# A change to a kernel

A Trainium2 kernel in raw Bass. Each change is traced through the code before it is run; then its result is given, and at the end why.

## The inputs

From the reference program:

~~~python
D_MODEL = 2048
BATCH = 1
SEQ = 256
DEPTH = 1
DEC_BATCH = 8
DEC_SEQ = 8
PAST_LEN = 2048
PAGE_SIZE = 128
MIX_WIDTH = D_MODEL // 2
RWKV_HEAD_DIM = 64
RWKV_HEADS = MIX_WIDTH // RWKV_HEAD_DIM
DECAY_RANK = 64
AAA_RANK = 64
GATE_RANK = 128
SGU_CHUNK = 128
SGU_GROUPS = 8
SGU_GROUP_DIM = MIX_WIDTH // SGU_GROUPS
XATTN_HEADS = 4
XATTN_HEAD_DIM = MIX_WIDTH // XATTN_HEADS
MEM_LEN = 256
N_BRANCH = 3
D_FF = 11 * D_MODEL // 4
CONV_WIDTH = 3
RMS_EPS = 1e-6
LN_EPS = 1e-5
GN_EPS = 64e-5
N_SHIFT = 3 * MIX_WIDTH + DECAY_RANK + AAA_RANK + GATE_RANK
N_IN = N_SHIFT + 2 * MIX_WIDTH + MIX_WIDTH + N_BRANCH * D_MODEL
kernel_name = 'rwkv7_sgu_memxattn_gated_hybrid_step'
_drawn_inputs = setup_inputs
def setup_inputs(seed: int = 0) -> dict:
    key = jax.random.key(seed)
    ks = iter(jax.random.split(key, 48))
    f32 = jnp.float32
    L, D, W, F2 = DEPTH, D_MODEL, MIX_WIDTH, 2 * D_FF
    nrm = lambda shape, s: jax.random.normal(next(ks), shape, f32) * s
    gain = lambda shape: 1.0 + nrm(shape, 0.05)
    return {
        'x_prompt': nrm((BATCH, SEQ, D), 1.0),
        'x_sample': nrm((DEC_BATCH, DEC_SEQ, D), 1.0),
        'mem_prompt': nrm((BATCH, MEM_LEN, D), 1.0),
        'state_wkv': nrm((L, DEC_BATCH, RWKV_HEADS, RWKV_HEAD_DIM, RWKV_HEAD_DIM), 0.3),
        'state_shift': nrm((L, DEC_BATCH, N_SHIFT), 1.0),
        'cache_mem_k': nrm((L, DEC_BATCH, MEM_LEN, XATTN_HEADS, XATTN_HEAD_DIM), 1.0),
        'cache_mem_v': nrm((L, DEC_BATCH, MEM_LEN, XATTN_HEADS, XATTN_HEAD_DIM), 1.0),
        'state_ffn_conv': nrm((L, DEC_BATCH, CONV_WIDTH - 1, F2), 1.0),
        'g_pre_mix': gain((L, D)),
        'w_in': nrm((L, D, N_IN), D ** -0.5),
        'mu_shift': jax.random.uniform(next(ks), (L, N_SHIFT), f32),
        'w0': jax.random.uniform(next(ks), (L, W), f32, -5.0, -0.5),
        'w_decay': nrm((L, DECAY_RANK, W), DECAY_RANK ** -0.5),
        'a0': nrm((L, W), 0.5),
        'w_aaa': nrm((L, AAA_RANK, W), AAA_RANK ** -0.5),
        'w_gate': nrm((L, GATE_RANK, W), GATE_RANK ** -0.5),
        'k_k': 0.85 + nrm((L, W), 0.05),
        'k_a': gain((L, W)),
        'r_k': nrm((L, RWKV_HEADS, RWKV_HEAD_DIM), 0.1),
        'lnx_w': gain((L, W)),
        'lnx_b': nrm((L, W), 0.02),
        'sgu_g': gain((L, W)),
        'sgu_b': nrm((L, W), 0.02),
        'w_s': nrm((L, SGU_GROUPS, SGU_CHUNK, SGU_CHUNK), SGU_CHUNK ** -0.5),
        'b_s': 1.0 + nrm((L, SGU_GROUPS, SGU_CHUNK), 0.1),
        'g_mem': gain((L, D)),
        'w_mem_k': nrm((L, D, W), D ** -0.5),
        'w_mem_v': nrm((L, D, W), D ** -0.5),
        'w_branch': nrm((L, N_BRANCH, W, D), W ** -0.5),
        'w_out': nrm((L, D, D), D ** -0.5),
        'g_post_mix': gain((L, D)),
        'g_pre_ffn': gain((L, D)),
        'w_up': nrm((L, D, F2), D ** -0.5),
        'conv_w': nrm((L, CONV_WIDTH, F2), CONV_WIDTH ** -0.5),
        'conv_b': nrm((L, F2), 0.02),
        'w_down': nrm((L, D_FF, D), D_FF ** -0.5),
        'g_post_ffn': gain((L, D)),
    }
def setup_inputs(seed=0):
    import zlib
    import numpy as np
    out = dict(_drawn_inputs(seed))
    spreads = {}
    factors = {'lnx_b': 6.371, 'sgu_b': 2.835, 'conv_b': 3.433}
    for name, (base, spread) in spreads.items():
        noise = np.random.default_rng([zlib.crc32(name.encode()), seed]).standard_normal(out[name].shape)
        drawn = base * np.exp(spread * noise) if base else spread * noise
        out[name] = __import__('jax').numpy.asarray(drawn.astype(out[name].dtype))
    for name, factor in factors.items():
        out[name] = (out[name] * factor).astype(out[name].dtype)
    return out
~~~

## The kernel

This version passes the check below. Parts that the changes do not touch are left out, as marked.

~~~python
from contextlib import ExitStack, contextmanager
import concourse.bass as bass
from concourse import mybir
F32 = mybir.dt.float32
F32R = mybir.dt.float32r
ALU = mybir.AluOpType
ACT = mybir.ActivationFunctionType
AX_X = mybir.AxisListType.X
ds = bass.ds
P = 128
D = 2048
KD = D // P
TP, NB, TB = 256, 8, 8
TS = NB * TB
T = TP + TS
W = D // 2
KW = W // P
# ... lines 18 to 21 left out
CH = 64
NCK = TP // CH
NC = NCK + 1
XT_ = T + 24
# ... lines 26 to 48 left out
for _name, _n in PARAMS:
# ... lines 50 to 52 left out
class Prog:
# ... lines 54 to 59 left out
    def do(self, ins, name=None):
        name = name or self.own
        ins.then_inc(self.sem(name), 1)
        self.n[name] = self.n.get(name, 0) + 1
        self.eng.wait_ge(self.sem(name), self.value(name))
    @contextmanager
    def loop(self, start, end, per):
        with self.eng.Fori(start, end) as i:
            first = {m: self.n.get(m, 0) for m in per}
            self.k, self.i = dict(per), i
            for m in per:
                self.n[m] = first[m] - per[m] * start
            before = dict(self.n)
            yield i
            got = {m: self.n[m] - before.get(m, 0) for m in self.n if self.n[m] != before.get(m, 0)}
            assert got == {m: v for m, v in per.items() if v}, (got, per)
        self.k = {}
        for m in per:
            self.n[m] = first[m] + per[m] * (end - start)
def hybrid_step(nc, A, O):
    ctx = ExitStack()
    with ctx:
        sems = {}
        def S(name):
            if name not in sems:
                sems[name] = ctx.enter_context(nc.semaphore(name))
            return sems[name]
# ... lines 87 to 98 left out
        qr = sb("q", [P, KW * XT_])
# ... lines 100 to 113 left out
        bank = [ctx.enter_context(nc.psum_tensor(f"bank{i}", [P, 512], F32)) for i in range(8)]
# ... lines 115 to 121 left out
        def c5(ap):
            return ap.rearrange("p (c t) -> p c t", c=NC)
# ... lines 124 to 153 left out
        def hi_unit(act, c, k=0, i=0, pk=None):
# ... lines 155 to 158 left out
            act.activation(hi[c % NS][:, :], raw[c % 2][:, :], ACT.Copy).then_inc(S("hi_done"), 1)
# ... lines 160 to 173 left out
        def pe_group_steps(pe, u, t, xh, xl, units, uk=0, tk=0, i=0, chunks=None):
# ... lines 175 to 206 left out
        m_id = sb("m_id", [P, CH])
# ... lines 208 to 251 left out
        def sp_memory(sp):
            for k in range(2):
                sp.dma_start(mem_tok[k], A["mem_prompt"][128 * k:128 * k + 128, :]).then_inc(S("mem_in"), 16)
        def sp_parameters_and_x(sp):
# ... lines 256 to 268 left out
            for k in range(2):
                sp.dma_start(x_tok[k], A["x_prompt"][128 * k:128 * k + 128, :]).then_inc(S("x_in"), 16)
            sp.dma_start(x_tok[2], A["x_sample"]).then_inc(S("x_in"), 16)
# ... lines 272 to 345 left out
        def mem_pe(pe):
            pe.wait_ge(S("mem_lo"), 8)
            for u in range(16):
# ... lines 349 to 357 left out
                for tt in range(2):
                    t = 2 * g + tt
                    if u % 4 == 0:
                        bank_free(pe, t)
                    for k in range(4):
                        kk, r = 4 * (u % 4) + k, slice(128 * tt, 128 * tt + 128)
# ... lines 364 to 367 left out
        def mem_act(act, aa):
            for u in range(16):
# ... lines 370 to 376 left out
                if u % 4 == 3:
                    for t in range(2 * (u // 4), 2 * (u // 4) + 2):
# ... lines 379 to 383 left out
                        act.activation(mkv_stage[t % 4], bank[t % 4][:, :], ACT.Copy).then_inc(S(f"tile_out{t % 4}"), 1)
# ... lines 385 to 387 left out
        def mem_dve(dve, vv):
# ... lines 389 to 391 left out
            for u in range(16):
                lo_unit(dve, u + 2)
                if u == 3:
                    dve.wait_ge(S("sum_x"), 1)
                    vv.do(dve.tensor_scalar(ss[:, 2:5], ss[:, 2:5], 1.0 / D, RMS_EPS, ALU.mult, ALU.add), "ms_ready")
                elif u == 4:
# ... lines 398 to 400 left out
                elif u == 5:
                    norm_x(1)
                    norm_x(2)
                elif 7 <= u < 15:
# ... lines 405 to 407 left out
        def mem_pool(pool):
            for t in range(8):
                pool.wait_ge(S(f"tile_out{t % 4}"), t // 4 + 1)
                g, tt = t // 2, t % 2
                dst = O["mem_k"] if g < 2 else O["mem_v"]
                pool.dma_start(dst[128 * tt:128 * tt + 128, 512 * (g % 2):512 * (g % 2) + 512], mkv_stage[t % 4])\
                    .then_inc(S(f"mem_stored{t % 4}"), 16)
        def split_x_act(act, aa):
            act.wait_ge(S("x_g"), KD)
            tile_ready(act, 15)
            for c in range(4):
                aa.do(act.activation(ah[:, 4 * c:4 * c + 4, :], mix[:, 4 * c:4 * c + 4, :], ACT.Copy), "xn_hi")
# ... lines 420 to 430 left out
        ATT_P = [(f"ps{n}", f"pp{n}", f"po{n}") for n in range(8)]
# ... lines 432 to 442 left out
        ORDER_RW.append("ps0")
        for n in range(8):
            ORDER_RW += ([f"ps{n + 1}"] if n < 7 else []) + [f"pp{n}", f"po{n}"]
        ORDER_RW += ["wz", "wq"]
        AT_STEP, _n = {}, 0
        for name in ORDER_RW:
            _n += STEPS_RW.get(name, 0)
            AT_STEP[name] = _n
        ALL_W = 8 * UNITS_W
        assert AT_STEP["kt0"] >= 66 and _n <= ALL_W, (AT_STEP, ALL_W)
        class Beside:
            def __init__(self, lag, unit, group):
                self.n, self.lag, self.unit, self.group = 0, lag, unit, group
            def due(self, step):
                while self.n < UNITS_W and 8 * (self.n + 1) + self.lag <= step:
# ... lines 458 to 461 left out
            def before(self, name):
                self.due(AT_STEP[name])
        def beside_act(act):
            def unit(n):
                hi_unit(act, U_W + n + 2)
            def group(g):
                for c in range(2):
                    b = (T_W + 2 * g + c) % 4
                    tile_ready(act, U_W + 2 * g + 1, part=c + 1)
                    if g < 4:
                        act.activation(q[:, 2 * g + c, 0:T], bank[b][:, 0:T], ACT.Copy).then_inc(S(f"tile_out{b}"), 1)
# ... lines 473 to 476 left out
                    act.activation(rw[:, k, 0:TP], bank[b][:, 0:TP], ACT.Copy, scale=keep_mu[:, k:k + 1])
                    act.activation(s8[:, :, 1:TB], p8[:, :, 1:TB], ACT.Copy, scale=keep_mu[:, k:k + 1])
                    act.activation(last_t.rearrange("p (s k) -> p s k", s=NB + 1)[:, :, k],
                                   bank[b][:, TP - 1:T].rearrange("p (s t) -> p s t", t=1)[:, 0:65:8, 0], ACT.Copy)\
                       .then_inc(S("rw_part"), 1)
            return Beside(1, unit, group)
        def beside_dve(dve):
            def unit(n):
                lo_unit(dve, U_W + n + 2)
            def group(g):
                for c in range(2) if g >= 4 else ():
# ... lines 488 to 490 left out
                    dve.scalar_tensor_tensor(out=rw[:, k, 1:TP], in0=bank[b][:, 0:TP - 1], scalar=mu, in1=rw[:, k, 1:TP],
                                             op0=ALU.mult, op1=ALU.add)
                    s8 = rw[:, k, TP:T].rearrange("p (b t) -> p b t", b=NB)
                    p8 = bank[b][:, TP:T].rearrange("p (b t) -> p b t", b=NB)
                    dve.scalar_tensor_tensor(out=s8[:, :, 1:TB], in0=p8[:, :, 0:TB - 1], scalar=mu, in1=s8[:, :, 1:TB],
                                             op0=ALU.mult, op1=ALU.add)
                    dve.scalar_tensor_tensor(out=s8[:, :, 0], in0=p8[:, :, 0], scalar=keep_mu[:, k:k + 1], in1=s8[:, :, 0],
                                             op0=ALU.mult, op1=ALU.add).then_inc(S(f"tile_out{b}"), 1)
            return Beside(2, unit, group)
        wa_in, sg = qr[:, 0:T], qr[:, T:2 * T]
        s0t = qr[:, 896:1408].rearrange("p (b v) -> p b v", b=NB)
        alm = qr[:, 1408:1920].rearrange("p (b t) -> p b t", b=NB)
        st_ = [qr[:, 1920 + 64 * c:1984 + 64 * c] for c in range(NCK)]
        zc = wk[:, 0:2 * T]
        zc3 = zc.rearrange("p (c k) -> p c k", c=NC)
        v_, alp, be, ka, rh, t_x, t_ad, t_bd, t_bo, t_rt, t_bk, ka_t, t_ck, bon = [wslot(n) for n in range(2, 16)]
        v_t, t_a2, t_b2, alp_t = v_, t_x, be, t_bo
# ... lines 508 to 514 left out
        sq = qr[:, 2316:2636]
        wlr = qr[:, 640:896]
        pend_p, pend_s = qr[:, 2176:2180], qr[:, 2180:2188]
        sp_out = qr[0:64, 2188:2316]
        s_out = zz[0:64, 640:1664]
        s0raw = zz[64:128, 640:1664]
        RING = (4, 5, 7)
        PR = {}
        for _n in ["A", "bonus", "B", "beT", "Cb", "A2", "B2", "Bk", "vT", "RT1", "B4", "Ck", "kaT", "RT2", "s0t",
                   "Q", "QT", "Z0", "Z0s", "Q2", "QT2", "XB", "Z1", "QT4", "alT", "Z2", "z", "za", "ssq", "Z3", "X4", "G",
# ... lines 525 to 535 stand in the diff
        def shift_pool(pool):
            pool.wait_ge(S("shift_stage"), 2)
            pool.dma_start(O["shift_p"], sh_stage[0:KSH, 0:128]).then_inc(S("shift_stored"), 16)
            pool.dma_start(O["shift_s"][0:102, :], sh_stage[KSH:128, 0:128]).then_inc(S("shift_stored"), 16)
            pool.dma_start(O["shift_s"][102:208, :], sh_stage[0:106, 128:256]).then_inc(S("shift_stored"), 16)
        def wkv_pool(pool, pp):
            def load_low(j):
                n = slice(128 * j, 128 * j + 128)
                pool.dma_start(wlr[0:64, 0:128], A["w_decay"][:, n]).then_inc(S("pair_in"), 16)
                pool.dma_start(wlr[64:128, 0:128], A["w_aaa"][:, n]).then_inc(S("pair_in"), 16)
            def load_state(j):
                for h in range(2):
                    dst = s0raw.rearrange("v (b h k) -> v b h k", b=NB, h=2)[:, :, h, :]
                    pool.dma_start(dst, A["state_wkv"][:, 2 * j + h].rearrange("b v k -> v b k")).then_inc(S("pair_in"), 16)
            def load_gate(j):
                pool.dma_start(wlr[:, 128:256], A["w_gate"][:, 128 * j:128 * j + 128]).then_inc(S("gate_in"), 16)
# ... lines 552 to 556 left out
            pool.wait_ge(S("at_ps"), at_base(NB) + 24 - 3)
            pp.do(pool.memset(mixf, 0.0), "mix_zero")
            for j in range(KW):
                pool.wait_ge(S("wkv_ps"), PS0 + NPR * j + PR["A"] + 1)
                load_low(min(j + 1, KW - 1))
                pool.wait_ge(S("wkv_ps"), PS0 + NPR * j + PR["s0t"] + 1)
                load_state(min(j + 1, KW - 1))
# ... lines 564 to 570 stand in the diff
                pool.dma_start(O["wkv_p"][2 * j:2 * j + 2].rearrange("h v k -> v h k"),
                               sp_out.rearrange("v (h k) -> v h k", h=2)).then_inc(S("state_stored"), 16)
                if j + 1 < KW:
                    pool.wait_ge(S("wkv_ps"), PS0 + NPR * (j + 1))
                    load_gate(j + 1)
                if j == 3:
                    pool.wait_ge(S("parts"), parts_of(U_BR[1] - 1))
                    for n, dst in enumerate((bh, bl)):
                        pool.dma_start(dst[:, :, :].rearrange("p k t -> p (k t)"), A["sgu_parts"][n]).then_inc(S("sgu_back"), 16)
        def row_(tile):
            return rw[:, slice(tile, tile + 1) if isinstance(tile, int) else ds(tile, 1), 0:T].rearrange("p k t -> p (k t)")
        def prepare_kk(dve, vv, j):
            vv.do(dve.tensor_scalar(kkv, row_(j + 8), pcol("k_k", j), None, ALU.mult))
            vv.do(dve.tensor_tensor(sq, kkv, kkv, ALU.mult), "kk_sq")
        def prepare_logs(dve, vv, j):
            dve.wait_ge(S("low_out"), 2 * j + 2)
            vv.do(dve.tensor_scalar(ldx, ldx, -0.5 * C_DECAY, -0.5 * C_DECAY, ALU.mult, ALU.add))
            vv.do(dve.tensor_tensor_scan(cum, m_sc[:, :], ldx, 0.0, ALU.mult, ALU.add))
            vv.do(dve.tensor_tensor(ldx, cum, ldx, ALU.subtract), "logs")
            vv.do(dve.tensor_scalar(av, av, 0.5, 0.5, ALU.mult, ALU.add))
        def prepare_k(dve, vv, j, first=False):
            tmp = t_bd if first else row_(j + 15)
            vv.do(dve.tensor_scalar(tmp, av, -1.0, pcol("k_a", j), ALU.add, ALU.mult))
            vv.do(dve.scalar_tensor_tensor(out=row_(j + 8), in0=tmp, scalar=1.0, in1=row_(j + 8), op0=ALU.add, op1=ALU.mult))
        def prepare_norm(dve, vv, j):
            dve.wait_ge(S("kk_root"), j + 1)
# ... lines 597 to 599 left out
        def prepare_al(dve, vv, j):
            dve.wait_ge(S("exps"), 3 * (j + 1))
            vv.do(dve.scalar_tensor_tensor(out=alp, in0=kkv, scalar=-1.0, in1=ldx, op0=ALU.mult, op1=ALU.mult))
            vv.do(dve.tensor_copy(alm_own, alp[:, TP:T].rearrange("p (b t) -> p b t", b=NB)))
        def prepare_ops(dve, vv, j):
            vv.do(dve.tensor_tensor(ka, row_(j + 8), cum, ALU.mult))
            vv.do(dve.tensor_tensor(be, av, cum, ALU.mult))
            vv.do(dve.tensor_tensor(rh, row_(j), pt, ALU.mult), "ops_ready")
        def prepare_rest(dve, vv, j):
            vv.do(dve.scalar_tensor_tensor(out=rk, in0=row_(j), scalar=pcol("r_k", j), in1=row_(j + 8), op0=ALU.mult,
# ... lines 610 to 612 left out
        alm_own = qr[:, 1408:1408 + 72 * NB].rearrange("p (b t) -> p b t", b=NB)[:, :, 0:TB]
        def wkv_start_dve(dve, vv, beside):
# ... lines 615 to 619 left out
            vv.do(dve.memset(st_[0], 0.0), "ring_out")
# ... lines 621 to 623 left out
            beside.before("wq")
            dve.wait_ge(S("wkv_ps"), 3)
            vv.do(dve.tensor_scalar(sq, pbank("ssq")[:, 0:T], 1e-24, None, ALU.max), "ring_out")
            prepare_logs(dve, vv, 0)
            beside.due(AT_STEP["wq"] + 8)
            prepare_k(dve, vv, 0, True)
            beside.due(AT_STEP["wq"] + 12)
            prepare_norm(dve, vv, 0)
            prepare_al(dve, vv, 0)
            beside.due(AT_STEP["wq"] + 20)
            prepare_ops(dve, vv, 0)
            prepare_rest(dve, vv, 0)
            beside.due(10 ** 6)
# ... lines 637 to 645 stand in the diff
        def wkv_dve(dve, vv, n):
            u = U_BR[n]
# ... lines 648 to 654 stand in the diff
                            for c in range(2):
                                add_branch(dve, vv, n, j // 3, c, i)
                        units[0] += 1
                def ps(name):
                    dve.wait_ge(S("wkv_ps"), PS0 + NPR * i + PR[name] + 1)
                def tt(o, a, b, op, sem=None):
                    vv.do(dve.tensor_tensor(o, a, b, op), sem)
                def masked(o, name, m, sem="ring_out"):
                    ps(name)
                    m = m[:, :, :] if len(m.shape) == 3 else bmid(m[:, :], NC)
                    tt(c5(o), c5(pbank(name)[:, 0:T]), m, ALU.mult, sem)
                def plain(o, name, n=T):
                    ps(name)
                    vv.do(dve.tensor_copy(o[:, 0:n], pbank(name)[:, 0:n]), "ring_out")
                def plus(o, name, n=T):
                    ps(name)
                    tt(o[:, 0:n], o[:, 0:n], pbank(name)[:, 0:n], ALU.add, "ring_out")
                def c3(ap):
                    return ap.rearrange("p (c t) -> p c t", t=CH)
                masked(t_ad, "A", m_ad)
                ps("bonus")
# ... lines 676 to 733 stand in the diff
                tt(sam, sam, bc(pend_s, HD), ALU.mult, "ring_out")
# ... lines 735 to 760 stand in the diff
                vv.do(dve.tensor_scalar(ym, ym, pcol("lnx_w", i), pcol("lnx_b", i), ALU.mult, ALU.add))
# ... lines 762 to 768 stand in the diff
                 "sam_ready": 1, "y_out": 1, "ym_sq": 1, "gated_out": 1, "gate_free": 4}
        def shift_act(act, aa):
            act.wait_ge(S("last_ps"), 1)
            aa.do(act.activation(sh_stage[:, 0:128], bank[4][:, 0:128], ACT.Copy), "shift_stage")
            aa.do(act.activation(sh_stage[0:106, 128:256], bank[4][0:106, 128:256], ACT.Copy), "shift_stage")
        def prepare_act(act, aa, j, ps=None, beside=None):
# ... lines 775 to 780 stand in the diff
            aa.do(act.activation(ldx, pbank("z")[:, 0:T], ACT.Tanh, scale=0.5,
                                 bias=half_b[:, ds(j, 1) if ps else slice(0, 1)]), "low_out")
            if ps:
                ps("za")
            else:
                act.wait_ge(S("wkv_ps"), 2)
            aa.do(act.activation(av, pbank("za")[:, 0:T], ACT.Tanh, scale=0.5,
                                 bias=half_b[:, ds(j + 8, 1) if ps else slice(8, 9)]), "low_out")
            act.wait_ge(S("logs"), j + 1)
            aa.do(act.activation(pt, cum, ACT.Exp), "exps")
            aa.do(act.activation(cum, cum, ACT.Exp, scale=-1.0), "exps")
            aa.do(act.activation(ldx, ldx, ACT.Exp), "exps")
            if beside:
                beside.due(AT_STEP["wq"] + 12)
            if ps:
                act.wait_ge(S("ring_out"), OUT0 + N_OUT * (j - 1) + OUT["ssq"] + 1)
            else:
                act.wait_ge(S("ring_out"), 2)
            aa.do(act.activation(sq, sq, ACT.Sqrt), "kk_root")
# ... lines 800 to 810 stand in the diff
                        branch_act_unit(act, units[0], i)
                        units[0] += 1
                def ps(name):
# ... lines 814 to 823 stand in the diff
            pe.transpose(bank[4][0:106, 128:256], last_t[:, 128:234], ident[:, :]).then_inc(S("last_ps"), 1)
        def wkv_start_pe(pe, steps):
            def products(n):
                for _ in range(n):
                    next(steps, None)
            products(STEPS_RW["wz"])
            pe.wait_ge(S("low_ready"), 1)
            pe.wait_ge(S("pair_in"), 64)
            for h, name in enumerate(("z", "za")):
                r = slice(64 * h, 64 * h + 64)
                pe.matmul(pbank(name)[:, 0:T], wlr[r, 0:128], wa_in[r, :], start=True, stop=True).then_inc(S("wkv_ps"), 1)
            products(STEPS_RW["wq"])
            pe.wait_ge(S("kk_sq"), 1)
            pe.matmul(pbank("ssq")[:, 0:T], blk[:, :], sq, start=True, stop=True).then_inc(S("wkv_ps"), 1)
            products(ALL_W)
            pe.wait_ge(S("low_out"), 2)
        def wkv_pe(pe, n):
            u, t = U_BR[n], T_BR[n]
            with pe.Fori(4 * n, 4 * n + 4) as i:
                done = [0]
                def stream():
                    for g in range(2):
                        cu, ct = u - 24 * n + 3 * g, t - 32 * n + 4 * g
                        yield from pe_group_steps(pe, cu, ct, ah, al_, 2, 6, 8, i)
                        if n == 0:
                            pe.wait_ge(S("heads_lo"), 4)
                        else:
                            pe.wait_ge(S("sgu_back"), 32)
                        yield from pe_group_steps(pe, cu + 2, ct + 2, bh, bl, 1, 6, 8, i)
                steps = stream()
                def wait(name, value):
                    value = pe.to_reg(value)
                    pe.wait_ge(S("low_ready"), 1)
                    pe.wait_ge(S(name), value)
                def begin(name, *needs):
                    p = PR[name]
                    assert p == done[0], name
                    for _ in range(STEPS.get(p, 0) - (Y_STEPS if name == "mean" else 0)):
# ... lines 862 to 876 stand in the diff
                    done[0] += 1
                def heads(out, pairs, start=True, stop=True, **kw):
                    for h in range(2):
                        r = slice(64 * h, 64 * h + 64)
                        for n, (a, b) in enumerate(pairs):
                            last = pe.matmul(out[r, :], a[r, :], b[r, :], start=start and n == 0,
                                             stop=stop and n == len(pairs) - 1, **kw)
                    return last
                def each(name, a, b, needs=(), n=NC):
                    o = begin(name, *needs)
# ... lines 887 to 890 left out
                def turned(name, src, chunks=range(NC)):
                    o = begin(name)
                    for n, c in enumerate(chunks):
                        for h in range(2):
                            r = slice(64 * h, 64 * h + 64)
                            last = pe.matmul(o[r, 64 * n:64 * n + 64], src[r, 64 * c:64 * c + 64], m_id[r, :], start=True, stop=True)
# ... lines 897 to 903 left out
                def apply(name, factor, chunks, *needs):
                    o = begin(name, *needs)
# ... lines 906 to 908 left out
                o = begin("A")
                wait("ops_ready", i + 1)
                for c in range(NC):
# ... lines 912 to 914 left out
                o = begin("bonus")
                wait("rk_ready", i + 1)
                end(pe.matmul(o[:, 0:T], blk[:, :], rk, start=True, stop=True))
                each("B", be, alp)
                turned("beT", be)
                each("Cb", be, rh)
                each("A2", t_bd, t_ad, ("Cb",))
                each("B2", t_ad, t_bd)
                each("Bk", ka, alp)
                wait("v_copied", i + 1)
                turned("vT", v_)
                each("RT1", t_b2, t_rt, ("B2",))
                each("B4", t_a2, t_b2)
                each("Ck", ka, rh)
                turned("kaT", ka)
                each("RT2", t_bd, t_rt, ("B4",))
                o = begin("s0t")
# ... lines 932 to 934 left out
                each("Q", t_rt, t_bo, ("RT2",), NCK)
                each("QT", t_bo, t_rt, (), NCK)
                apply("Z0", t_rt, range(NCK))
                apply("Z0s", t_rt, range(NCK, NC))
                each("Q2", t_b2, t_a2, ("QT",), NCK)
                each("QT2", t_a2, t_b2, (), NCK)
                each("XB", t_bk, v_t)
                apply("Z1", t_b2, range(NCK), "Z0s")
                each("QT4", t_ad, t_bd, ("QT2",), NCK)
                turned("alT", alp, range(1, NCK))
                apply("Z2", t_bd, range(NCK), "Z1")
                o = begin("z")
                wait("pair_in", 64 * i + 128)
                end(pe.matmul(o[:, 0:T], wlr[0:64, 0:128], wa_in[0:64, :], start=True, stop=True))
                o = begin("za")
                end(pe.matmul(o[:, 0:T], wlr[64:128, 0:128], wa_in[64:128, :], start=True, stop=True))
                o = begin("ssq")
                wait("kk_sq", i + 2)
                end(pe.matmul(o[:, 0:T], blk[:, :], sq, start=True, stop=True))
                apply("Z3", t_rt, range(NCK), "Z2")
                o = begin("X4", "s0t")
                end(heads(o[:, 0:64], [(alm[:, b, :], s0t[:, b, :]) for b in range(NB)]))
                o = begin("G", "Z3")
                for c in range(1, NCK):
                    last = heads(ch(o, c - 1), [(ch(alp_t, c - 1), zb(c))])
                end(last)
                def state(c):
                    o = begin(f"S{c}", f"S{c - 1}" if c else "G")
                    end(heads(o[:, 0:64], [(zb(c), ch(t_x, c)), (ch(ka_t, c), ch(v_t, c))] + ([(ch(step_, c - 1), st_[c - 1])] if c else [])))
# ... lines 964 to 966 left out
                o = begin("S4")
                wait("sam_ready", i + 1)
                end(heads(o[:, :], [(zb(NCK), sam.rearrange("p b v -> p (b v)")), (ch(ka_t, NCK), vtm.rearrange("p b v -> p (b v)"))]))
                state(3)
                o = begin("X", "S2")
# ... lines 972 to 974 left out
                for _ in range(Y_STEPS):
                    next(steps, None)
                wait("ring_out", OUT0 + N_OUT * i + 1 + OUT["X"])
                wait("gated_out", i + 1)
                for c in range(NC):
                    terms = [(ch(t_x, c), zcb(c)), (ch(v_t, c), ch(t_ck, c))]
                    if 0 < c < NCK:
                        terms.append((st_[c - 1], ch(rh, c)))
                    heads(ch(bank[6], c), terms, stop=c < NCK, skip_group_check=c == NCK)
                for b in range(NB):
                    w = slice(TP + 8 * b, TP + 8 * b + 8)
                    last = heads(bank[6][:, w], [(s0t[:, b, :], rh[:, w])], start=False, stop=b == NB - 1, skip_group_check=True)
                last.then_inc(S("y_ps"), 1)
                o = begin("mean")
                wait("y_out", i + 1)
                end(pe.matmul(o[:, 0:T], blk[:, :], y_, start=True, stop=True))
                for m in range(2):
                    o = begin(f"tr{m}", "S4")
# ... lines 993 to 995 left out
                o = begin("trp", "S3")
                end(pe.transpose(o[0:64, 0:128], st_[3], ident[:, :]))
                o = begin("var")
                wait("ym_sq", i + 1)
                end(pe.matmul(o[:, 0:T], blk[:, :], ysq, start=True, stop=True))
                o = begin("g")
                wait("gate_in", 16 * i + 16)
# ... lines 1003 to 1006 left out
        def guv_pe(pe):
            def loop(a, b):
                with pe.Fori(a, b) as i:
                    for g in range(2):
                        pe_group(pe, U_GUQ + 2 * g, T_GUQ + 2 * g, ah, al_, 2, 4, 4, i, None if g else "xn_lo")
            loop(0, 3)
            pe.wait_ge(S("v_sum"), 1)
            pe.matmul(bank[4][:, 0:T], ones[:, :], v_mu, start=True, stop=True).then_inc(S("sgu_ps"), 1)
            loop(3, 4)
        def guv_act(act, aa):
            def group(k, g, dst, at, i):
                for h in range(2):
                    hi_unit(act, U_GUQ + 2 * g + 2 + h, k, i)
                for c in range(2):
                    t = T_GUQ + 2 * g + c
                    tile_ready(act, U_GUQ + 2 * g + 1, 2 * k, i, c + 1)
                    o = dst[:, ds(4 * i + at + 2 * g + c, 1), 0:T].rearrange("p k t -> p (k t)")
# ... lines 1024 to 1035 left out
        def guv_dve(dve, vv):
# ... lines 1037 to 1042 left out
            vv.do(dve.tensor_reduce(v_mu, gv.rearrange("p k t -> p t k"), AX_X, ALU.add), "v_sum")
# ... lines 1044 to 1047 left out
            vv.do(dve.tensor_tensor(gv, gv, bmid(v_mu, KW), ALU.add), "v_centred")
            for u in range(U_GUQ + 12, U_GUQ + 16):
                if u == U_GUQ + 14:
                    dve.wait_ge(S("v_squares"), 1)
                    vv.do(dve.tensor_reduce(v_rs, sq_v.rearrange("p (k t) -> p t k", k=KW), AX_X, ALU.add), "v_sum")
# ... lines 1053 to 1060 left out
        def sgu_pool(pool):
            pool.wait_ge(S("xn_lo"), 4)
            pool.dma_start(ws_raw, A["w_s"].rearrange("g t s -> t g s")).then_inc(S("ws_in"), 16)
# ... lines 1064 to 1170 left out
        def attn_pool(pool):
            def load(b, dst, cache, mem, sem):
                src = A[cache][b].rearrange("(m p) h d -> p m (h d)", p=P) if b < NB else O[mem].rearrange("(m p) c -> p m c", p=P)
                pool.dma_start(dst, src).then_inc(S(sem), 16)
# ... lines 1175 to 1187 left out
            for n, src in enumerate((bh, bl)):
                pool.dma_start(A["sgu_parts"][n], src[:, :, :].rearrange("p k t -> p (k t)")).then_inc(S("sgu_away"), 16)
# ... lines 1190 to 1250 left out
        def attn_act(act, aa, beside):
# ... lines 1252 to 1255 left out
            def exps(n):
# ... lines 1257 to 1398 left out
        def add_branch(dve, vv, n, g, c, i):
# ... lines 1400 to 1404 left out
            dve.scalar_tensor_tensor(out=gate, in0=gate, scalar=1.0, in1=bank[tb % 4][:, 0:T],
                                     op0=ALU.add, op1=ALU.mult).then_inc(S(f"tile_out{tb % 4}"), 1)
# ... lines 1407 to 1436 left out
        def add_squares_dve(dve, n, k=0, i=0):
            dve.wait_ge(S("tile_squares"), lin(n + 1, k, i))
            dve.wait_ge(S("squares_added"), lin(n + (4 if n >= KD else 2), k, i))
            dve.tensor_tensor(red, red, gs[:, n % 2, :], ALU.add).then_inc(S("squares_added"), 1)
        def start_squares_dve(dve, before):
            for n in range(2):
                dve.memset(red, 0.0).then_inc(S("squares_added"), 1)
                dve.wait_ge(S("squares_added"), before + n + 1)
# ... lines 1445 to 1448 left out
        def out_act(act, aa):
# ... lines 1450 to 1453 left out
            with act.Fori(0, 4) as i:
                for g in range(2):
                    for h in range(2):
                        hi_unit(act, U_OUT + 2 * g + 2 + h, 4, i)
                    for c in range(2):
# ... lines 1459 to 1461 left out
                        act.activation(mo[:, ds(4 * i + 2 * g + c, 1), :].rearrange("p k t -> p (k t)"),
                                       bank[t % 4][:, 0:T], ACT.Copy).then_inc(S(f"tile_out{t % 4}"), 1)
# ... lines 1464 to 1478 left out
        def rms_squares_act(act, aa, src, sq, ready=None):
# ... lines 1480 to 1509 left out
        def res_pool(pool, pp):
            pool.wait_ge(S("bl_ready"), 2)
            for k in range(2):
                pool.dma_start(x2_tok[k], A["x_prompt"][128 * k:128 * k + 128, :]).then_inc(S("x2_in"), 16)
            pool.dma_start(x2_tok[2], A["x_sample"]).then_inc(S("x2_in"), 16)
# ... lines 1515 to 1582 left out
        def down_pe(pe, u, t, k=0, i=0, c=0):
            pe.wait_ge(S("ff_lo"), lin(c, 2 if k else 0, i))
            for g in range(4):
                pe.wait_ge(S("lo_done"), lin(u + g + 1, 12 if k else 0, i))
                s = (u + g) % NS
                for c4 in range(4):
                    tt = t + 4 * g + c4
# ... lines 1590 to 1603 left out
        def ffn_act(act, aa):
            def rows(u, t, q, g, k=0, i=0):
                tk, pk = (24, 32) if k else (0, 0)
                for c in range(2):
# ... lines 1608 to 1612 left out
                    act.activation(smp_c(ext)[:, l, :, 2:2 + TB], bank[b][:, TP:T].rearrange("p (b t) -> p b t", b=NB),
                                   ACT.Copy).then_inc(S(f"tile_out{b}"), 1)
# ... lines 1615 to 1653 left out
        def ffn_dve(dve, vv):
            def conv(t, q, k=0, i=0):
                l, half = q % 4, q // 4 % 2
                dst = cval if half else cgate
# ... lines 1658 to 1684 left out
            def down(u, t, g, k=0, i=0):
                for c in range(4):
                    tt = t + 4 * g + c
# ... lines 1688 to 1690 left out
                    dve.tensor_tensor(f, f, bank[b][:, 0:T], ALU.add).then_inc(S(f"tile_out{b}"), 1)
                    dve.wait_ge(S(f"tile_out{b}"), lin(tt // 4 + 1, 6 if k else 0, i))
# ... lines 1693 to 1944 left out
~~~

## The check

Each version is built for the chip and then run in the instruction-level simulator with its race detector on. The run must end, and the outputs must be finite and agree with the reference within bounds. A version can fail by a data race, a semaphore race, a deadlock, NaN or inf, wrong values, a read of memory that it has not written, or a refusal by the build. The simulator fills memory that was never written with NaN and refuses most reads of bytes that still belong to an earlier tile.

## Change 1, to the kernel above

~~~diff
--- before.py
+++ after.py
@@ -525,12 +525,14 @@
                    "S0", "S1", "S2", "S4", "S3", "X", "mean", "tr0", "tr1", "trp", "var", "g"]:
             PR[_n] = len(PR)
         NPR = len(PR)
-        OUT = {}
+        OUT, OUT_A = {}, {}
         for _n in PR:
-            if _n not in ("z", "za", "g"):
+            if _n in ("vT", "kaT", "s0t", "alT", "tr0", "tr1", "trp"):
+                OUT_A[_n] = len(OUT_A)
+            elif _n not in ("z", "za", "g"):
                 OUT[_n] = len(OUT)
-        N_OUT = len(OUT)
-        PS0, OUT0 = 3, 2
+        N_OUT, N_OUT_A = len(OUT), len(OUT_A)
+        PS0, OUT0, OUT0_A = 3, 2, 1
         def pbank(name):
             return bank[6] if name == "g" else bank[RING[PR[name] % 3]]
         def shift_pool(pool):
@@ -564,7 +566,7 @@
                 if j:
                     pool.wait_ge(S("state_stored"), 48 * j)
                 pp.do(pool.memset(rwr[:, KSH * T + 250:KSH * T + 251], 0.0), "state_free")
-                pool.wait_ge(S("ring_out"), OUT0 + N_OUT * j + OUT["trp"] + 1)
+                pool.wait_ge(S("turned_out"), OUT0_A + N_OUT_A * (j + 1))
                 for h in range(2):
                     src = s_out.rearrange("v (b h k) -> v b h k", b=NB, h=2)[:, :, h, :]
                     pool.dma_start(O["wkv_s"][:, 2 * j + h].rearrange("b v k -> v b k"), src).then_inc(S("state_stored"), 16)
@@ -637,9 +639,9 @@
             for t in range(4):
                 dve.wait_ge(S(f"tile_out{t}"), 14 if t >= 2 else 15)
             dve.wait_ge(S("mix_zero"), 1)
-        STEPS = {"A": 2, "bonus": 1, "A2": 2, "RT1": 3, "Ck": 2, "RT2": 2, "s0t": 1, "Q": 3, "Q2": 2, "XB": 1, "Z1": 2, "alT": 1, "Z2": 2,
-                 "z": 1, "Z3": 3, "G": 2, "S0": 2, "S1": 2, "S3": 1, "X": 1, "mean": 5, "tr0": 1, "tr1": 1, "var": 3, "g": 2}
-        Y_STEPS = 2
+        STEPS = {"A": 7, "beT": 2, "A2": 1, "RT1": 2, "Ck": 1, "RT2": 2, "s0t": 1, "Q": 2, "Q2": 2, "XB": 1, "Z1": 2, "alT": 1,
+                 "Z2": 2, "z": 1, "Z3": 2, "G": 2, "S0": 2, "S1": 2, "S2": 2, "S4": 1, "S3": 1, "X": 2, "mean": 7}
+        Y_STEPS = 3
         STEPS = {PR[_n]: v for _n, v in STEPS.items()}
         assert sum(STEPS.values()) == 48, sum(STEPS.values())
         UNIT_END = [next(p for p in range(NPR) if sum(STEPS.get(x, 0) for x in range(p + 1)) >= 8 * (j + 1)) for j in range(6)]
@@ -648,7 +650,7 @@
             with vv.loop(4 * n, 4 * n + 4, PER_V) as i:
                 units = [0]
                 def stream(p):
-                    while units[0] < 6 and UNIT_END[units[0]] <= p:
+                    while units[0] < 6 and UNIT_END[units[0]] < p:
                         j = units[0]
                         lo_unit(dve, u - 24 * n + j + 2, 6, i)
                         if j % 3 == 2:
@@ -676,58 +678,53 @@
                 tt(bon, pbank("bonus")[:, 0:T], row_(i + 16), ALU.mult, "ring_out")
                 masked(t_bd, "B", m_bd, None)
                 tt(c5(t_bo)[:, 0:NCK], c5(pbank("B")[:, 0:T])[:, 0:NCK], bmid(m_bo[:, :], NCK), ALU.mult, "ring_out")
-                tt(c5(t_rt), c5(t_ad), bmid(m_id[:, :], NC), ALU.add)
                 ps("beT")
                 vv.do(dve.tensor_copy(zc3[:, :, 0:64], c5(pbank("beT")[:, 0:T])), "ring_out")
                 ps("Cb")
                 tt(zc3[:, :, 64:128], c5(pbank("Cb")[:, 0:T]), m_in[:, :, :], ALU.mult, "ring_out")
+                tt(c5(t_rt), c5(t_ad), bmid(m_id[:, :], NC), ALU.add)
                 plain(t_a2, "A2")
                 plain(t_b2, "B2")
-                stream(PR["B2"])
                 masked(t_bk, "Bk", m_st)
-                plain(v_t, "vT")
+                stream(PR["RT1"])
                 plus(t_rt, "RT1")
                 plain(t_bd, "B4")
-                stream(PR["B4"])
                 masked(t_ck, "Ck", m_in)
-                plain(ka_t, "kaT")
+                stream(PR["RT2"])
                 plus(t_rt, "RT2")
-                stream(PR["RT2"])
-                ps("s0t")
-                vv.do(dve.tensor_copy(qr[:, 896:1408], pbank("s0t")[:, :]), "ring_out")
                 prepare_kk(dve, vv, i + 1)
                 plain(t_a2, "Q", TP)
                 plain(t_b2, "QT", TP)
                 plain(zc, "Z0", 512)
                 ps("Z0s")
                 vv.do(dve.tensor_copy(zc[:, 512:640], pbank("Z0s")[:, 0:128]), "ring_out")
-                stream(PR["Z0s"])
+                stream(PR["Q2"])
                 plain(t_ad, "Q2", TP)
                 plain(t_bd, "QT2", TP)
                 plain(t_x, "XB")
                 plus(zc, "Z1", 512)
-                stream(PR["Z1"])
                 plain(t_rt, "QT4", TP)
-                plain(alp_t, "alT", 192)
+                stream(PR["Z2"])
                 plus(zc, "Z2", 512)
-                stream(PR["Z2"])
                 ps("ssq")
                 vv.do(dve.tensor_scalar(sq, pbank("ssq")[:, 0:T], 1e-24, None, ALU.max), "ring_out")
+                stream(PR["Z3"])
                 plus(zc, "Z3", 512)
                 prepare_logs(dve, vv, i + 1)
                 ps("X4")
                 tt(t_x[:, TP:T], t_x[:, TP:T], pbank("X4")[:, 0:64], ALU.add, "ring_out")
                 ps("G")
                 tt(c3(step_), c3(pbank("G")[:, 0:192]), bmid(m_id[:, :], NCK - 1), ALU.add, "ring_out")
+                dve.wait_ge(S("turned_out"), OUT0_A + N_OUT_A * i + OUT_A["s0t"] + 1)
                 tt(sam, bmid(t_x[:, TP:T], NB), bc(m_e8[:, :], HD), ALU.mult)
                 tt(vtm, bmid(v_t[:, TP:T], NB), bc(m_e8[:, :], HD), ALU.mult, "sam_ready")
-                stream(PR["G"])
                 def state(c):
                     ps(f"S{c}")
                     vv.do(dve.tensor_scalar(st_[c], pbank(f"S{c}")[:, 0:64], pend_p[:, c:c + 1], None, ALU.mult), "ring_out")
                 state(0)
+                prepare_k(dve, vv, i + 1)
                 state(1)
-                prepare_k(dve, vv, i + 1)
+                stream(PR["S2"])
                 state(2)
                 ps("S4")
                 tt(sam, pbank("S4")[:, :].rearrange("p (b v) -> p b v", b=NB), s0t, ALU.add)
@@ -735,26 +732,20 @@
                 state(3)
                 ps("X")
                 tt(t_x[:, 64:TP], t_x[:, 64:TP], pbank("X")[:, 0:192], ALU.add, "ring_out")
+                stream(PR["X"])
                 prepare_norm(dve, vv, i + 1)
-                stream(PR["X"])
+                prepare_al(dve, vv, i + 1)
                 dve.wait_ge(S("y_ps"), i + 1)
                 vv.do(dve.tensor_copy(y_, bank[6][:, 0:T]), "y_out")
-                prepare_al(dve, vv, i + 1)
                 ps("mean")
                 vv.do(dve.scalar_tensor_tensor(out=ym, in0=pbank("mean")[:, 0:T], scalar=-1.0 / HD, in1=y_,
                                                op0=ALU.mult, op1=ALU.add), "ring_out")
                 tt(ysq, ym, ym, ALU.mult, "ym_sq")
-                dve.wait_ge(S("state_free"), i + 1)
-                for m in range(2):
-                    ps(f"tr{m}")
-                    vv.do(dve.tensor_copy(s_out[:, 512 * m:512 * m + 512], pbank(f"tr{m}")[0:64, :]), "ring_out")
-                ps("trp")
-                vv.do(dve.tensor_copy(sp_out, pbank("trp")[0:64, 0:128]), "ring_out")
                 prepare_ops(dve, vv, i + 1)
                 ps("var")
                 vv.do(dve.tensor_scalar(ysq, pbank("var")[:, 0:T], 1.0 / HD, GN_EPS, ALU.mult, ALU.add), "ring_out")
-                stream(PR["var"])
                 prepare_rest(dve, vv, i + 1)
+                stream(NPR)
                 dve.wait_ge(S("gn_sqrt"), i + 1)
                 vv.do(dve.reciprocal(ysq, ysq))
                 tt(ym, ym, ysq, ALU.mult)
@@ -762,7 +753,6 @@
                 tt(ym, ym, bon, ALU.add)
                 ps("g")
                 tt(row_(i), ym, bank[6][:, 0:T], ALU.mult, "gated_out")
-                stream(NPR)
         def bmid(ap, n):
             return ap.rearrange("p (o t) -> p o t", o=1).broadcast_to([ap.shape[0], n, ap.shape[1]])
         PER_V = {"dve": 23, "kk_sq": 1, "logs": 1, "ring_out": N_OUT, "rk_ready": 1, "ops_ready": 1,
@@ -775,6 +765,10 @@
             if beside:
                 beside.before("wq")
             if ps:
+                i = j - 1
+                for name, dst, n in (("vT", v_t, T), ("kaT", ka_t, T), ("s0t", qr[:, 896:1408], 512), ("alT", alp_t, 192)):
+                    ps(name)
+                    aa.do(act.activation(dst[:, 0:n], pbank(name)[:, 0:n], ACT.Copy), "turned_out")
                 ps("z")
             else:
                 act.wait_ge(S("wkv_ps"), 1)
@@ -800,11 +794,19 @@
             if beside:
                 beside.due(10 ** 6)
             if ps:
-                ps("mean")
+                ps("tr0")
+                act.wait_ge(S("state_free"), j)
+                for m in range(2):
+                    ps(f"tr{m}")
+                    aa.do(act.activation(s_out[:, 512 * m:512 * m + 512], pbank(f"tr{m}")[0:64, :], ACT.Copy), "turned_out")
+                ps("trp")
+                aa.do(act.activation(sp_out, pbank("trp")[0:64, 0:128], ACT.Copy), "turned_out")
+            else:
+                aa.do(act.activation(v_, row_(j + 16), ACT.Copy), "turned_out")
             act.wait_ge(S("ops_ready"), j + 1)
             aa.do(act.activation(v_, row_(j + 16), ACT.Copy), "v_copied")
         def wkv_act(act, aa, n):
-            with aa.loop(4 * n, 4 * n + 4, {"low_out": 2, "exps": 3, "kk_root": 1, "v_copied": 1, "gn_sqrt": 1}) as i:
+            with aa.loop(4 * n, 4 * n + 4, {"low_out": 2, "exps": 3, "kk_root": 1, "v_copied": 1, "gn_sqrt": 1, "turned_out": N_OUT_A}) as i:
                 units = [0]
                 def stream(p):
                     while units[0] < 6 and UNIT_END[units[0]] < p:
@@ -814,10 +816,8 @@
                     stream(PR[name])
                     act.wait_ge(S("wkv_ps"), PS0 + NPR * i + PR[name] + 1)
                 prepare_act(act, aa, i + 1, ps)
-                ps("var")
                 act.wait_ge(S("ring_out"), OUT0 + N_OUT * (i + 1))
                 aa.do(act.activation(ysq, ysq, ACT.Sqrt), "gn_sqrt")
-                stream(NPR)
         def shift_pe(pe):
             pe.wait_ge(S("rw_part"), KSH)
             pe.transpose(bank[4][:, 0:128], last_t[:, 0:128], ident[:, :])
@@ -862,15 +862,19 @@
                         next(steps, None)
                     if p < 3:
                         wait("ring_out", OUT0 + N_OUT * i)
-                    need = [OUT[m] for m in needs]
+                        wait("turned_out", OUT0_A + N_OUT_A * i)
+                    need = list(needs)
                     if p >= 3 and name != "g":
                         before = list(PR)[p - 3]
-                        if before in OUT:
-                            need.append(OUT[before])
+                        if before in ("z", "za"):
+                            wait("low_out", 2 * i + 3 + (before == "za"))
                         else:
-                            wait("low_out", 2 * i + 3 + (before == "za"))
-                    if need:
-                        wait("ring_out", OUT0 + N_OUT * i + 1 + max(need))
+                            need.append(before)
+                    by_dve, by_act = [OUT[m] for m in need if m in OUT], [OUT_A[m] for m in need if m in OUT_A]
+                    if by_dve:
+                        wait("ring_out", OUT0 + N_OUT * i + 1 + max(by_dve))
+                    if by_act:
+                        wait("turned_out", OUT0_A + N_OUT_A * i + 1 + max(by_act))
                     return pbank(name)
                 def end(ins):
                     ins.then_inc(S("wkv_ps"), 1)
~~~

### Trace

1. Hunks in order.
 - Numbering: `OUT` loses vT, kaT, s0t, alT, tr0, tr1, trp. They enter `OUT_A` (7 entries), counted by a new semaphore `turned_out` with base `OUT0_A = 1`.
 - `wkv_pool`: the state store waits `turned_out` >= 1+7(j+1) instead of a `ring_out` value.
 - `STEPS`, `Y_STEPS`: PE product steps are redistributed over ring entries; `Y_STEPS` becomes 3.
 - DVE `stream`: `<= p` becomes `< p`.
 - `wkv_dve`: seven copies are removed, `t_rt` init and the prepare calls move, stream points move, and a `turned_out` wait is added before `sam`/`vtm`.
 - `prepare_act`: copies to v_t, ka_t, s0t, alp_t, s_out, sp_out on ACT; in the start path one `v_` copy counted on `turned_out`.
 - `wkv_act`: the loop dict gains `turned_out`; the trailing `ps("var")` and `stream(NPR)` go.
 - PE `begin`: needs are split between the two semaphores.

2. Counts. `PR` order from the listing and the calls: A0 bonus1 B2 beT3 Cb4 A2 5 B2 6 Bk7 vT8 RT1 9 B4 10 Ck11 kaT12 RT2 13 s0t14 Q15 QT16 Z0 17 Z0s18 Q2 19 QT2 20 XB21 Z1 22 QT4 23 alT24 Z2 25 z26 za27 ssq28 Z3 29 X4 30 G31 S0 32 S1 33 S2 34 S4 35 S3 36 X37 mean38 tr0 39 tr1 40 trp41 var42 g43, so NPR=44. `N_OUT_A`=7, and N_OUT=44-3-7=34. `STEPS`: 7+2+1+2+1+2+1+2+2+1+2+1 = 24, +2+1+2+2+2+2+2+1+1+2+7 = 48. The assert holds.

3. DVE `ring_out` order against `OUT`: A, bonus, B, beT, Cb, A2, B2, Bk, RT1, B4, Ck, RT2, Q, QT, Z0, Z0s, Q2, QT2, XB, Z1, QT4, Z2, ssq, Z3, X4, G, S0, S1, S2, S4, S3, X, mean, var. That is 34, in ring order. `vv.loop` asserts equality with `PER_V`; 23 "dve" increments are kept, since only moves occur and all removed copies were "ring_out". S4's increment is `tt(sam, sam, ...,"ring_out")`, before `state(3)`. Counts agree.

4. ACT order: vT, kaT, s0t, alT, tr0, tr1, trp: 7, matching `OUT_A`. The base of 1 comes from the start path's `v_` copy. `aa.loop` needs `n["turned_out"]` = 1 there; `do` creates it. PE at i=0, p<3 waits `turned_out` >= 1: met. At i=1 it waits 8, the last being trp of pass 0. Closed. The second v_ copy in the start path writes the same data, in order behind a wait in `aa.do`. It reads `row_(j+16)`, j=0: the rw tile 16, and writes `v_`, slot 2 of `wslot`. Is row 16 finished before the first copy? Before, the copy followed `ops_ready`>=1 from DVE, which follows `beside.due(10**6)` only partly: `prepare_ops` runs after `due(AT_STEP["wq"]+20)`. In the new start path the copy has no `ops_ready` wait.

5. What orders that early copy? rw tiles are written by ACT (`activation(rw[:, k, 0:TP]...)`) and then by DVE (`scalar_tensor_tensor(out=rw[:, k, 1:TP]...)`), whose last instruction increments `tile_out{b}`. ACT's own waits in the start path: `low_out`'s ps, `logs`>=1, `ring_out`>=2, i.e. the DVE `sq` max, then `kk_root`, then `beside.due(10 ** 6)`. ACT finishing its part does not mean DVE finished its mu part for tile 16. Are v tiles late? Group g>=4 covers two tiles each; with k presumably 2(g-4)+c plus an order, 24+ rw tiles come from `UNITS_W`. The mapping of g to k is in omitted lines 473-476 and 488. DVE at `ring_out` 2 has passed `beside.before("wq")`, so whichever groups were due by AT_STEP["wq"] are done.

6. How far is "wq"? `ORDER_RW` ends with "wz","wq", and `_n <= ALL_W = 8*UNITS_W`. DVE's `due` completes unit n when 8(n+1)+2 <= step. The remaining `due(wq+8)`, `+12`, `+20` and 10**6 show that a handful of units stay after wq. wq's kk_sq product needs rw tile 8 (`row_(j+8)`), read in `prepare_kk` before `beside.before("wq")`, in omitted lines 615-619. Tile 16 with k=2(g-4)+c is g=12; whether the final groups contain k=16..23 depends on the order. The race question is live only if tile 16's group lies among the last groups. The number of groups: 4 q groups plus 13 for the KSH=26 rw tiles (N_SHIFT/128 = 3328/128 = 26), and U units are two per group, so UNITS_W=34 and ALL_W=272. Tile 16 in plain order is g=12, units 24 and 25; DVE runs it at step 8·26+2=210. Tiles 24/25 (wa, gate) are needed before "wz" (`low_ready`), so with plain order wz must come after step 8·34, beyond the stream. The order is therefore permuted or the low tiles come early; the positions of v's tiles are hidden in lines 473-476.

7. Another order on the same copy: does anything else write `v_` or read its bytes? `v_` is wk slot 2. DVE start writes alp, be, ka, rh in other slots. Two identical ACT writes then `v_copied`; PE reads v_ only after `v_copied`. Slot 2 earlier belonged to attention or weight scratch; the early copy is now not behind `ops_ready`, but ACT has already waited `ring_out`>=2, which DVE reached after prior work. DVE's prepare writes alp (slot 3) from about the same time, so the slots are likely free by then. This closes for memory reuse as far as the printed lines show.

8. ACT copies versus readers. vT: v_t = v_ in place; PE's turned reads v_ into the bank, `wkv_ps` vT signals PE completion. No earlier PE reader of v_ is unfinished. kaT: ka_t is written after kaT's matmul; ka's readers Bk, kaT, Ck are earlier on PE, and matmuls complete in program order by the Trainium skill's TensorE page. ka_t's slot is separate. s0t (qr 896:1408) is read by X4, S4 and y; writing it in pass i+1 follows y_ps in PE order. alT into alp_t = t_bo: t_bo's readers Q and QT are both before alT on PE. The DVE write of t_bo in the next pass at B waits PE B(i+1), behind the p<3 `turned_out` wait. Closed.

9. PE readers and needs. XB reads v_t: its `before` is alongside; p=21, before=PR 18 Z0s, only `ring_out`. Does PE know the ACT copy of vT is done? vT p=8; Ck p=11 has before=vT, so PE waits `turned_out` vT. kaT(12) is waited at Q (15), s0t(14) at Z0s-1=17 Z0. X4 names "s0t". alT(24) is waited at za(27); G reads alp_t after it. S's read ka_t after Q. tr0(39) at var(42); tr1 at g: excluded by `name != "g"`, so no wait, and g is in bank 6. Next A (p=0) waits all. z's before is QT4 (23). Closed.

10. DVE and ACT across each other. DVE reads v_t in vtm: the added wait on s0t value covers vT. y reads t_ck, v_t on PE. DVE reads s0t in the S4 sum: covered by the same wait. DVE `masked(t_bo)` wrote t_bo before ACT's alT; PE's Q waits "RT2" in `ring_out`, above B, and alT follows on PE. ACT reading wkv_ps sees it only transitively through PE, as elsewhere. PSUM banks: the ring bank's next PE write waits the right semaphore; DVE and ACT read different ring entries in different banks, with reuse at distance 3. Closed.

11. `t_rt` init moved after Cb: is t_rt still read? Its readers from the prior pass are done, and RT1 waits "B2", later than it in DVE order. t_ad is written at A. PE's "B2" need covers it. `t_x = t_a2`-alias is written at XB, after QT2; unchanged.

12. Moved prepare calls. `prepare_k` uses tmp=`row_(j+15)`, with j=i+1: row i+16, v's current tile, so it must follow bon's use and the v_ copy. It did before too. av needs za; `prepare_logs` waits low_out 2(i+1)+2. `prepare_al` now precedes the `y_` copy: it writes alp and alm_own. PE readers of alp are A, B, Bk, alT and X; of alm X4 — none later than X, which DVE already awaited. It waits `exps` 3(i+2), ACT-only after logs. ACT between: exps come after `low_out`, kk_root waits `ring_out` ssq, no dependence on y. `prepare_ops` writes ka, be, rh after mean; rh's last reader y has `y_ps` waited. Closed.

13. Order deadlock: ACT after kk_root waits tr0, then state_free j=i+1, then trp, then ops_ready i+2, v_copied, then `ring_out` full. `state_free` is posted by Pool from `state_stored` 48j, behind `wkv_ps` A and s0t of the pass, which PE posts before tr0. PE tr0 needs "S4" and before=X's: `ring_out`. trp needs S3 and mean. var needs ym_sq, tr0 via ACT. DVE ops waits on ACT's exps and `kk_root`, both posted before ACT waits for tr0. The stream: DVE `stream(p)` takes units with UNIT_END < p. Cumulative steps: A7, beT9, A2 10, RT1 12, Ck13, RT2 15, s0t16, Q18, Q2 20, XB21, Z1 23, alT24, Z2 26, z27, Z3 29, G31, S0 33, S1 35, S2 37, S4 38, S3 39, X41, mean48. UNIT_END = beT(3), s0t(14), alT(24), S0... 8·4=32: S0(32), 40: X(37), 48: mean(38).

14. Units on DVE: unit0 at stream(RT1), unit1 at Q2 (19), unit2 at Z2, unit3 at S2, unit4 at NPR, not at X as 37<37 is false; unit5 at NPR. lo_unit j+2 is needed by PE's unit j+2 steps; lookahead is two units. Unit 5's PE steps (40..48) need lo of unit u+5, produced by DVE j=3 at S2. The next pass's unit 0 needs j=4 at this pass's NPR. Bank tiles: j=2's add_branch at Z2 frees two banks; PE's next tiles have four banks. ACT: hi for j=3 at `ps("tr0")`, with kk_root awaiting none: ps points on ACT are vT, kaT, s0t, alT, z, za, tr0, tr1, trp. Unit0 at vT, unit1 at alT(24), unit2 at z (26), then units 3,4,5 at tr0.

15. Does PE's unit 5 get its hi? hi of unit 5 is j=3 on ACT, emitted at `stream(PR["tr0"])`, before the wait, so not dependent on mean. ACT reaches it after kk_root. At `lo_unit(j)` on DVE waits hi of the same unit j+2: DVE j=3 (S2) needs ACT unit 3, after kk_root, which needs ssq and `logs`. DVE's S2 work does not block that. Unit 4 hi needs raw loaded and slot free, hi[c%NS], possibly freed by PE of an earlier unit; ACT j=4's hi is c=u+6, j=5's is u+7. If NS=3, hi of u+6 needs PE to finish u+3 (step 32, S0), u+7 needs u+4 (step 40, X). `branch_act_unit` at j=5 waits for PE to reach unit 5's end (step 48, mean). PE mean steps need lo/hi of u+5, and y's Y_STEPS of 3 before `gated_out`. All of these depend on DVE up to X, and DVE until X needs ACT only for exps and S-path copies before tr0. Of this pass's ring entries, ACT's state copies then gate var only. No cycle. But `gated_out` i+1 in `wait` is for row i-1... DVE posts it at the end of the prior pass; now `stream(NPR)` precedes `gated_out`, needing PE units 4 and 5 of that pass; these finish by mean. No cycle.

16. Removing ACT's `ps("var")`: the ysq sqrt waits `ring_out` OUT0+34(i+1), which is var, the last. Its omitted `stream(NPR)` loses nothing: units<38 all emitted at tr0(39). Each ACT loop emits six. Closed.

17. Pool waits 1+7(j+1): trp of pass j. s_out = zz[0:64], sp_out qr[0:64]: 64 partitions, PSUM source legal on ACT. s0t copy slices `[:, 0:512]` on both sides. `n` shadowing in `prepare_act` loop is local. `i = j-1` for j=i+1 is unused mostly. v_t written by ACT instead of DVE; `pend`/float32r dtype unknown but `ACT.Copy` handles it.

18. Weighing. No build refusal, hang or count fault is visible. Riskiest is the early start copy of `row_(16)` into `v_`: if it were early its value is overwritten by the second copy, yet a read unordered with DVE's mu writes would be a data race. The printed order rests on ACT's `ring_out` >= 2, behind DVE's `before("wq")` only; units after wq stay open on DVE, and `prepare_k(…, True)` uses `t_bd` as tmp precisely because `row_(15)` may not be free then. ACT writes that very row in `beside.due(10 ** 6)` or before, and DVE's addition for the last groups (lag 2 against 1) follows with only `tile_out` as signal. If tile 16 sits in the last groups, the copy races with DVE. v tiles are the natural last ones, as r, k and the low-rank tiles are needed first, and `ops_ready` was the first sign the passing code used before copying. But `prepare_ops` itself precedes `due(10 ** 6)`, so the passing copy relied only on groups due by wq+20. With up to ALL_W steps after wq, tile 16, first of the v tiles, is likely in by then and may or may not be in by wq. The forecast leans to a pass, with a data race on that copy as the main alternative.

Verdict before the run: it passes the check (chance of passing: 62 in 100).

### Result

The version passed the check.

## Why change 1 passed

A near version failed with a data race:

~~~text
PsumBankConflict: PSUM bank conflict (core 0): PE WRITE(bank5) and the earlier Activation READ(bank5) both use PSUM bank 5, partitions 0-31, and nothing orders them: the earlier instruction is Activation instruction #300 and engine PE is only synchronized with Activation instructions through #299.
Prior Instruction I-2017 : ACT Activation wait:S[wkv_ps]>=R[Activation_tmp_2014] out=[dt.float32@small_set+1152:[[1664, 64], [1, 512]]] in=[dt.float32@bank5_set:[[512, 64], [1, 512]], 0, 1, 0] func=ActivationFunctionType.Copy  update:S[turned_out]++1
[cut]
~~~

From that version to this one:

~~~diff
--- before.py
+++ after.py
@@ -533,5 +533,5 @@
                 OUT[_n] = len(OUT)
         N_OUT, N_OUT_A = len(OUT), len(OUT_A)
-        PS0, OUT0 = 3, 2
+        PS0, OUT0, OUT0_A = 3, 2, 1
         def pbank(name):
             return bank[6] if name == "g" else bank[RING[PR[name] % 3]]
@@ -567,5 +567,5 @@
                     pool.wait_ge(S("state_stored"), 48 * j)
                 pp.do(pool.memset(rwr[:, KSH * T + 250:KSH * T + 251], 0.0), "state_free")
-                pool.wait_ge(S("turned_out"), N_OUT_A * (j + 1))
+                pool.wait_ge(S("turned_out"), OUT0_A + N_OUT_A * (j + 1))
                 for h in range(2):
                     src = s_out.rearrange("v (b h k) -> v b h k", b=NB, h=2)[:, :, h, :]
@@ -716,5 +716,5 @@
                 ps("G")
                 tt(c3(step_), c3(pbank("G")[:, 0:192]), bmid(m_id[:, :], NCK - 1), ALU.add, "ring_out")
-                dve.wait_ge(S("turned_out"), N_OUT_A * i + OUT_A["s0t"] + 1)
+                dve.wait_ge(S("turned_out"), OUT0_A + N_OUT_A * i + OUT_A["s0t"] + 1)
                 tt(sam, bmid(t_x[:, TP:T], NB), bc(m_e8[:, :], HD), ALU.mult)
                 tt(vtm, bmid(v_t[:, TP:T], NB), bc(m_e8[:, :], HD), ALU.mult, "sam_ready")
@@ -802,4 +802,6 @@
                 ps("trp")
                 aa.do(act.activation(sp_out, pbank("trp")[0:64, 0:128], ACT.Copy), "turned_out")
+            else:
+                aa.do(act.activation(v_, row_(j + 16), ACT.Copy), "turned_out")
             act.wait_ge(S("ops_ready"), j + 1)
             aa.do(act.activation(v_, row_(j + 16), ACT.Copy), "v_copied")
@@ -861,4 +863,5 @@
                     if p < 3:
                         wait("ring_out", OUT0 + N_OUT * i)
+                        wait("turned_out", OUT0_A + N_OUT_A * i)
                     need = list(needs)
                     if p >= 3 and name != "g":
@@ -872,5 +875,5 @@
                         wait("ring_out", OUT0 + N_OUT * i + 1 + max(by_dve))
                     if by_act:
-                        wait("turned_out", N_OUT_A * i + 1 + max(by_act))
+                        wait("turned_out", OUT0_A + N_OUT_A * i + 1 + max(by_act))
                     return pbank(name)
                 def end(ins):
~~~

The weak place is the pass boundary. The ring uses `PR[name] % 3`: `tr1` is 40 (bank 5), `trp` is 41 (bank 7). Change 1 moves their readers to ACT. Within a pass, `begin` protects a bank through the entry three back, but `tr1` and `trp` have no later ring user: `g` is excluded by `name != "g"`. The next users are `bonus` (1, bank 5) and `B` (2, bank 7) of the following pass, and for `p < 3` only an explicit wait covers them. Here that is `wait("turned_out", OUT0_A + N_OUT_A * i)`: 8 for i=1, met only after the seed and all seven copies of pass 0.

The near version had only the `ring_out` wait there, which counts DVE. Its message shows an ACT copy of 64 partitions by 512 columns from bank 5, which fits `tr1`; the PE write is likely `bonus`. "Through #299" fits the `tr0` copy, awaited at `var` (42-3=39). The seed copy and `OUT0_A = 1` make the first wait 1; the reason for a nonzero base is not printed.

The rule comes from the code and message. The Trainium skill's PSUM page adds that TensorE writing and ScalarE reading one bank and quadrant at once collide.

On a chip. No chip run of this version is shown, and a pass in the simulator leaves that open.

The trace in hindsight. The forecast was right. Step 9 decided it: "tr1 at g: excluded by `name != "g"`, so no wait" and "Next A (p=0) waits all" name the gap and its cover, without saying that bank 5 and bank 7 depend on it.

Step 13 is false: "before=X's" for `tr0`; 39-3=36 is `S3`, and X (37) is the entry three before `tr1`. Step 10 is false: "`masked(t_bo)`"; `t_bo` is written by `tt` from `pbank("B")`. Step 15 is false in "DVE until X needs ACT only for exps": before X, `prepare_logs` waits on `low_out`, and `exps` is awaited only after X, in `prepare_al`. Step 4 is false in saying that `ops_ready` follows `beside.due(10**6)` "only partly": on DVE, `prepare_ops` comes before that call, as step 18 says.

Steps 5, 6 and 18 left the early `v_` copy open, resting on left-out group lines and a guessed 34 units. The run reports no race there. Steps 7 and 15 also rest on left-out lines; the pass shows no reuse fault or deadlock in this run.

To carry over. When PSUM evacuation moves from one engine to another with its own semaphore, list the last users of each ring bank and check that the first users in the next loop pass wait on the new reader's semaphore too. Include entries whose in-pass successor is exempt from the ring wait.
